# A change to a kernel

A Trainium2 kernel in Tile. Each change is traced through the code before it is run; then its result is given, and at the end why.

## The inputs

From the reference program:

~~~python
D_MODEL = 1024
BATCH = 1
SEQ = 1024
DEPTH = 2
GRID_W = 64
CTX_LEN = 256
N_MIXERS = 2
EPS = 1e-6
CHUNK = 128
A_WIDTH = 2 * D_MODEL
A_GROUPS = 8
A_GROUP_DIM = A_WIDTH // A_GROUPS
HEAD_DIM = 64
N_HEADS = D_MODEL // HEAD_DIM
N_KV_HEADS = 4
Q_PER_KV = N_HEADS // N_KV_HEADS
WINDOW = 128
BLOCK = 128
ROPE_THETA = 10000.0
N_FREQ = HEAD_DIM // 4
QKV_DIM = (N_HEADS + 2 * N_KV_HEADS) * HEAD_DIM
FFN_DIM = 2816
CONV_W = 3
N_LAYERS_A = (DEPTH + 1) // 2
N_LAYERS_B = DEPTH // 2
kernel_name = "hybrid_gmlp_swa_convglu_dit"
_drawn_inputs = setup_inputs
def setup_inputs(seed: int = 0) -> dict:
    key = jax.random.key(seed)
    ks = jax.random.split(key, 24)
    n = lambda k, shape: jax.random.normal(k, shape, jnp.float32)
    D, E, F = D_MODEL, A_WIDTH, FFN_DIM
    return {
        "x": n(ks[0], (BATCH, SEQ, D)),
        "c": n(ks[1], (BATCH, D)),
        "ctx": n(ks[2], (BATCH, CTX_LEN, D)),
        "c_ctx": n(ks[3], (D,)),
        "ada_w": n(ks[4], (DEPTH, D, 6 * D)) * (0.5 * D ** -0.5),
        "ada_b": n(ks[5], (DEPTH, 6 * D)) * 0.01,
        "norm_g": 1.0 + 0.05 * n(ks[6], (DEPTH, 4, D)),
        "a_w_in": n(ks[7], (N_LAYERS_A, D, 2 * E)) * D ** -0.5,
        "a_ln_g": 1.0 + 0.05 * n(ks[8], (N_LAYERS_A, E)),
        "a_ln_b": 0.02 * n(ks[9], (N_LAYERS_A, E)),
        "a_w_s": n(ks[10], (N_LAYERS_A, A_GROUPS, CHUNK, CHUNK)) * CHUNK ** -0.5,
        "a_b_s": 1.0 + 0.05 * n(ks[11], (N_LAYERS_A, A_GROUPS, CHUNK)),
        "a_w_out": n(ks[12], (N_LAYERS_A, E, D)) * E ** -0.5,
        "b_w_qkv": n(ks[13], (N_LAYERS_B, D, QKV_DIM)) * D ** -0.5,
        "b_b_qkv": 0.02 * n(ks[14], (N_LAYERS_B, QKV_DIM)),
        "b_sink": n(ks[15], (N_LAYERS_B, N_HEADS)),
        "b_w_o": n(ks[16], (N_LAYERS_B, N_HEADS * HEAD_DIM, D)) * (N_HEADS * HEAD_DIM) ** -0.5,
        "f_w_up": n(ks[17], (DEPTH, D, 2 * F)) * D ** -0.5,
        "f_conv_w": n(ks[18], (DEPTH, CONV_W, F)) * CONV_W ** -0.5,
        "f_conv_b": 0.02 * n(ks[19], (DEPTH, F)),
        "f_w_down": n(ks[20], (DEPTH, F, D)) * F ** -0.5,
    }
def setup_inputs(seed=0):
    import zlib
    import numpy as np
    out = dict(_drawn_inputs(seed))
    spreads = {}
    factors = {'a_ln_g': 5.141, 'a_ln_b': 8.0, 'a_b_s': 5.321, 'b_sink': 8.0, 'f_conv_b': 7.998}
    for name, (base, spread) in spreads.items():
        noise = np.random.default_rng([zlib.crc32(name.encode()), seed]).standard_normal(out[name].shape)
        drawn = base * np.exp(spread * noise) if base else spread * noise
        out[name] = __import__('jax').numpy.asarray(drawn.astype(out[name].dtype))
    for name, factor in factors.items():
        out[name] = (out[name] * factor).astype(out[name].dtype)
    return out
~~~

## The kernel

This version passes the check below.

~~~python
from contextlib import ExitStack
import numpy as np
import concourse.bass as bass
import concourse.tile as tile
from concourse import mybir
from concourse.masks import make_identity
from concourse._compat import with_exitstack
F32 = mybir.dt.float32
F32R = mybir.dt.float32r
AF = mybir.ActivationFunctionType
ALU = mybir.AluOpType
P = 128
D = 1024
KD = D // P
SEQ = 1024
CTX = 256
E = 2048
FFN = 2816
NF = FFN // P
EPS = 1e-6
BIG = 1.0e30
HD = 64
NH = 16
NKV = 4
FB = 4
@with_exitstack
def hybrid_kernel(
    ctx: ExitStack,
    tc: tile.TileContext,
    x_in, c_in, ctx_in, cctx_in, ada_w, ada_b, norm_g, w_in, ln_g, ln_b, w_s, b_s,
    w_out, w_qkv, b_qkv, sink_in, w_o, w_up, conv_w, conv_b, w_down, rope, out,
):
    nc = tc.nc
    V, S, G, T = nc.vector, nc.scalar, nc.gpsimd, nc.tensor
    const = ctx.enter_context(tc.tile_pool(name="const", bufs=1))
    sb = ctx.enter_context(tc.tile_pool(name="sb", bufs=1))
    ps = ctx.enter_context(tc.tile_pool(name="ps", bufs=1, space=bass.MemoryType.PSUM))
    dr = ctx.enter_context(tc.tile_pool(name="dr", bufs=1, space=bass.MemoryType.DRAM))
    uid = [0]
    def nm(s):
        uid[0] += 1
        return f"{s}_{uid[0]}"
    def t_raw():
        return sb.tile([P, 1024], F32, name=nm("raw"), tag="raw", bufs=3)
    def t_row(dt=F32, shape=(P, 1024)):
        return sb.tile(list(shape), dt, name=nm("row"), tag="row", bufs=7)
    def t_tmp(shape=(P, 648), dt=F32):
        return sb.tile(list(shape), dt, name=nm("tmp"), tag="tmp", bufs=8)
    def t_big(shape, dt=F32R):
        return sb.tile(list(shape), dt, name=nm("big"), tag="big", bufs=2)
    def t_act(shape=(P, 2, 644), dt=F32R):
        return sb.tile(list(shape), dt, name=nm("act"), tag="act", bufs=6)
    def t_y(shape=(P, 5, 1024), dt=F32):
        return sb.tile(list(shape), dt, name=nm("y"), tag="y", bufs=1)
    def t_acc():
        return sb.tile([P, 1024], F32, name=nm("acc"), tag="acc", bufs=2)
    def t_gate():
        return sb.tile([P, 1024], F32, name=nm("gate"), tag="gate", bufs=2)
    def t_sm(w=2):
        return sb.tile([P, w], F32, name=nm("sm"), tag="sm", bufs=24)
    def t_w(tag, dt=F32R, shape=(P, 1024)):
        return sb.tile(list(shape), dt, name=nm(tag), tag=tag, bufs=4)
    def psA(shape=(P, 2, 512)):
        return ps.tile(list(shape), F32, name=nm("psA"), tag="psA", bufs=2)
    def psB(shape=(P, 512)):
        return ps.tile(list(shape), F32, name=nm("psB"), tag="psB", bufs=4)
    def wsplit(dview, a):
        raw = t_raw()
        nc.sync.dma_start(raw.rearrange("p (a b) -> p a b", a=a), dview)
        hi, lo = t_w("wh"), t_w("wl")
        S.copy(hi, raw)
        V.tensor_sub(lo, raw, hi)
        return hi.rearrange("p (a b) -> p a b", a=a), lo.rearrange("p (a b) -> p a b", a=a)
    def w_cols(w, col):
        return wsplit(w[:, col:col + P].rearrange("(k p) n -> p k n", p=P), KD)
    def w_rows(w, row, col):
        return wsplit(w[row:row + 2 * P, col:col + 512].rearrange("(k p) n -> p k n", p=P), 2)
    def mm3(p, wh, wl, xh, xl, first, last):
        T.matmul(p, wh, xh, start=first, stop=False)
        T.matmul(p, wh, xl, start=False, stop=False)
        T.matmul(p, wl, xh, start=False, stop=last)
    vec = lambda v: v.rearrange("(k p) -> k p", p=P)
    def load_rows(dviews):
        R = sum(v.shape[0] for v in dviews)
        rows = t_tmp((P, P))
        o = 0
        for v in dviews:
            nc.sync.dma_start(rows[o:o + v.shape[0], :], v)
            o += v.shape[0]
        return rows, R
    def cols_of(rows, R, name):
        p = psB((P, P))
        T.transpose(out=p[:, :R], in_=rows[:R, :], identity=ident[:R, :R])
        cols = const.tile([P, R], F32, name=name)
        V.tensor_copy(cols, p[:, :R])
        return cols
    ident = const.tile([P, P], F32, name="ident")
    make_identity(nc, ident)
    ones = const.tile([P, P], F32, name="ones")
    G.memset(ones, 1.0)
    mhalf = const.tile([P, 1], F32, name="mhalf")
    G.memset(mhalf, -0.5)
    mone = const.tile([P, 2], F32, name="mone")
    G.memset(mone, -1.0)
    rstT = const.tile([P, 96], F32, name="rstT")
    modc = const.tile([P, 8, 2, 8], F32, name="modc")
    crows, cR = load_rows([vec(c_in[0]), vec(cctx_in)])
    adab, aR = load_rows([ada_b.rearrange("l (k p) -> (l k) p", p=P)])
    ngr, nR = load_rows([norm_g.rearrange("l i (k p) -> (l i k) p", p=P)])
    S.activation(crows[:cR, :], crows[:cR, :], AF.Silu)
    ccols = cols_of(crows, cR, "ccols")
    abcols = cols_of(adab, aR, "abcols")
    ngcols = cols_of(ngr, nR, "ngcols")
    slots = {}
    def mod_cols(l, m, s):
        if (l, m) not in slots:
            slots[(l, m)] = len(slots)
        return modc[:, slots[(l, m)], s, :]
    def finish_cols(l, m, s, p, ks):
        dst = mod_cols(l, m, s)[:, ks]
        V.tensor_tensor(out=dst, in0=p, in1=abcols[:, 48 * l + 8 * m:48 * l + 8 * m + 8][:, ks], op=ALU.add)
        if m in (1, 4):
            o = 32 * l + (0 if m == 1 else 16)
            V.scalar_tensor_tensor(out=dst, in0=dst, scalar=1.0, in1=ngcols[:, o:o + 8][:, ks],
                                   op0=ALU.add, op1=ALU.mult)
    def ada_steps(l, m, streams):
        accs = [t_acc() for _ in streams]
        for k in range(KD):
            raw = t_raw()
            nc.sync.dma_start(raw, ada_w[l, k * P:(k + 1) * P, m * D:(m + 1) * D])
            for s, acc in zip(streams, accs):
                cc = ccols[:, 8 * s + k:8 * s + k + 1]
                if k == 0:
                    V.tensor_scalar(out=acc, in0=raw, scalar1=cc, scalar2=None, op0=ALU.mult)
                else:
                    V.scalar_tensor_tensor(out=acc, in0=raw, scalar=cc, in1=acc, op0=ALU.mult, op1=ALU.add)
            yield
        if m in (2, 5):
            bb, ng = t_row(), t_row()
            nc.sync.dma_start(bb, ada_b[l, m * D:(m + 1) * D].partition_broadcast(P))
            nc.sync.dma_start(ng, norm_g[l, 1 if m == 2 else 3].partition_broadcast(P))
            for s, acc in zip(streams, accs):
                g = t_gate()
                for h in range(2):
                    hs = slice(h * 512, (h + 1) * 512)
                    p = psB()
                    T.matmul(p, ones, acc[:, hs], start=True, stop=True)
                    V.tensor_tensor(out=g[:, hs], in0=p, in1=bb[:, hs], op=ALU.add)
                V.tensor_tensor(out=g, in0=g, in1=ng, op=ALU.mult)
                gates[(l, m, s)] = g
        else:
            for s, acc in zip(streams, accs):
                p = psB()
                for k in range(KD):
                    T.matmul(p[:, k:k + 1], acc[:, k * P:(k + 1) * P], ones[:, 0:1], start=True, stop=True)
                finish_cols(l, m, s, p[:, 0:KD], slice(0, KD))
        yield
    gates = {}
    def chain(*gens):
        for g in gens:
            yield from g
    def step(gen, n=1):
        for _ in range(n):
            next(gen, None)
    xs = [None] + [dr.tile([10 * P, D], F32, name=f"xs{i}") for i in range(1, 4)]
    xT = [dr.tile([P, KD, 10 * P], F32, name=f"xT{i}") for i in range(4)]
    vscr = [dr.tile([5 * P, E], F32, name=f"vscr{i}") for i in range(2)]
    qscr = dr.tile([SEQ, 2 * D], F32, name="qscr")
    oscr = dr.tile([P, KD, 2, SEQ], F32, name="oscr")
    woscr = dr.tile([2, KD, P, 2, 512], F32, name="woscr")
    def src_row(stage, t):
        if stage == 0:
            return x_in[0, t * P:(t + 1) * P, :] if t < 8 else ctx_in[0, (t - 8) * P:(t - 7) * P, :]
        return xs[stage][t * P:(t + 1) * P, :]
    nrst = [0]
    def rstd_of(src):
        junk = t_tmp((P, 1024), mybir.dt.bfloat16)
        r = rstT[:, nrst[0]:nrst[0] + 1]
        nrst[0] += 1
        ss = t_sm(1)
        S.activation(junk, src, AF.Square, accum_out=ss)
        G.tensor_scalar(out=ss, in0=ss, scalar1=1.0 / D, scalar2=EPS, op0=ALU.mult, op1=ALU.add)
        G.tensor_tensor(out=r, in0=ss, in1=mhalf, op=ALU.pow)
        return r
    def normed(src, dst):
        r = rstd_of(src)
        G.tensor_scalar(out=dst, in0=src, scalar1=r, scalar2=0.0, op0=ALU.mult, op1=ALU.add)
    def flip(stage, t, xn):
        xt = t_row(shape=(P, KD, P))
        for q in range(2):
            p = psB((P, 4, P))
            for k in range(4):
                kk = 4 * q + k
                T.transpose(out=p[:, k, :], in_=xn[:, kk * P:(kk + 1) * P], identity=ident)
            S.copy(xt[:, 4 * q:4 * q + 4, :], p)
        S.dma_start(xT[stage][:, :, t * P:(t + 1) * P], xt)
        return xt
    def build(stage, l, mi, segs, zeros, W):
        hh, hl = t_big((P, KD, 648)), t_big((P, KD, 648))
        for k in range(KD):
            tm = t_tmp()
            for a, b in zeros:
                G.memset(tm[:, a:b], 0.0)
            for col, tok, n in segs:
                nc.sync.dma_start(tm[:, col:col + n], xT[stage][:, k, tok:tok + n])
            for col, tok, n in segs:
                s = 0 if tok < SEQ else 1
                V.tensor_scalar(out=tm[:, col:col + n], in0=tm[:, col:col + n],
                                scalar1=mod_cols(l, mi + 1, s)[:, k:k + 1], scalar2=mod_cols(l, mi, s)[:, k:k + 1],
                                op0=ALU.mult, op1=ALU.add)
            S.copy(hh[:, k, 0:W], tm[:, 0:W])
            V.tensor_sub(hl[:, k, 0:W], tm[:, 0:W], hh[:, k, 0:W])
        return hh, hl
    def halo(hb, xt, l, mi, c, col):
        tm = t_sm(KD)
        V.tensor_tensor(out=tm, in0=xt[:, :, c], in1=mod_cols(l, mi + 1, 0), op=ALU.mult)
        V.tensor_tensor(out=tm, in0=tm, in1=mod_cols(l, mi, 0), op=ALU.add)
        V.tensor_copy(hb[0][:, :, col], tm)
        V.tensor_sub(hb[1][:, :, col], tm, hb[0][:, :, col])
    def up_cols(p, w, hh, hl, c0, hw):
        wh, wl = w
        for k in range(KD):
            for i, (a, b) in enumerate(((wh, hh), (wh, hl), (wl, hh))):
                for h in range(2):
                    T.matmul(p[:, h, :hw], a[:, k, :], b[:, k, c0 + h * hw:c0 + (h + 1) * hw],
                             start=(k == 0 and i == 0), stop=(k == KD - 1 and i == 2))
    def wo_steps():
        for k in range(KD):
            raw = t_raw()
            nc.sync.dma_start(raw, w_o[0, k * P:(k + 1) * P, :])
            hi, lo = t_w("wh"), t_w("wl")
            S.copy(hi, raw)
            V.tensor_sub(lo, raw, hi)
            for z, (w, eng) in enumerate(((hi, S), (lo, G))):
                eng.dma_start(woscr[:, k, :, z, :].rearrange("h p n -> p h n"),
                              w.bitcast(F32).rearrange("p (h n) -> p h n", h=2))
            yield
    def post_norm(stage, t, y, gate, final=False, inplace=False):
        xr = t_row()
        nc.sync.dma_start(xr, src_row(stage, t))
        r = rstd_of(y)
        V.scalar_tensor_tensor(out=y, in0=y, scalar=r, in1=gate, op0=ALU.mult, op1=ALU.mult)
        V.tensor_tensor(out=xr, in0=xr, in1=y, op=ALU.add)
        if final:
            nc.sync.dma_start(out[0, t * P:(t + 1) * P, :], xr)
            return None
        xn = y if inplace else t_row()
        normed(xr, xn)
        S.dma_start(xs[stage + 1][t * P:(t + 1) * P, :], xr)
        return xn
    def down_group(w, f0, nf, acts, joff, y, first, order, last=None):
        units = {}
        def get(h, u):
            if (h, u) not in units:
                n = min(2, nf - 2 * u)
                units[(h, u)] = w_rows(w, (f0 + 2 * u) * P, h * 512)
            return units[(h, u)]
        def one(h, i):
            p = psB()
            j = joff[i]
            for f in range(nf):
                wh, wl = get(h, f // 2)
                ah, al = acts[f // 2]
                mm3(p, ah[:, f % 2, j:j + P], al[:, f % 2, j:j + P], wh[:, f % 2, :], wl[:, f % 2, :],
                    f == 0, f == nf - 1)
            yv = y[:, i, h * 512:(h + 1) * 512]
            if first:
                S.copy(yv, p)
            else:
                V.tensor_tensor(out=yv, in0=p, in1=yv, op=ALU.add)
        if last is None:
            for h in range(2):
                for i in order:
                    one(h, i)
        else:
            for n, i in enumerate(order):
                for h in range(2):
                    one(h, i)
                last(n, i)
    later = []
    def flushes():
        while later:
            later.pop(0)()
            yield
    def flush():
        for fn in later:
            fn()
        later.clear()
    def finisher(stage, tiles, y, gate, order, final, on_flip=None):
        xn = {}
        def do_flip(i):
            xt = flip(stage + 1, tiles[i], xn[i])
            if on_flip:
                on_flip(tiles[i], xt)
        def last(n, i):
            xn[i] = post_norm(stage, tiles[i], y[:, i, :], gate(tiles[i]), final)
            if final:
                return
            if n >= 2:
                do_flip(order[n - 2])
            if n == len(order) - 1:
                for m in order[-2:]:
                    later.append(lambda m=m: do_flip(m))
        return last
    LAT, MIX = [0, 1, 2, 3, 4], [5, 6, 7, 8, 9]
    hh0, hl0 = t_big((P, KD, 648)), t_big((P, KD, 648))
    xn0 = t_y()
    for i, t in enumerate(LAT):
        nc.sync.dma_start(xn0[:, i, :], src_row(0, t))
        normed(xn0[:, i, :], xn0[:, i, :])
    for qd in range(4):
        acc = t_acc()
        av = acc[:, 0:512].rearrange("p (s n) -> p s n", s=2)
        for kq in range(4):
            rv = t_act((P, 2, 2, 256), F32)
            for s in range(2):
                nc.sync.dma_start(
                    rv[:, :, s, :],
                    ada_w[0, kq * 256:(kq + 1) * 256, s * D + qd * 256:s * D + (qd + 1) * 256]
                    .rearrange("(k p) n -> p k n", p=P))
            for k in range(2):
                kk = 2 * kq + k
                cc = ccols[:, kk:kk + 1]
                if kk == 0:
                    V.tensor_scalar(out=av, in0=rv[:, k], scalar1=cc, scalar2=None, op0=ALU.mult)
                else:
                    V.scalar_tensor_tensor(out=av, in0=rv[:, k], scalar=cc, in1=av, op0=ALU.mult, op1=ALU.add)
        p = psB()
        for s in range(2):
            for k in range(2):
                T.matmul(p[:, 2 * s + k:2 * s + k + 1], av[:, s, k * P:(k + 1) * P], ones[:, 0:1],
                         start=True, stop=True)
        for s in range(2):
            finish_cols(0, s, 0, p[:, 2 * s:2 * s + 2], slice(2 * qd, 2 * qd + 2))
        for k in (2 * qd, 2 * qd + 1):
            pt = psA()
            for i in range(5):
                T.transpose(out=pt[:, i // 4, (i % 4) * P:(i % 4 + 1) * P], in_=xn0[:, i, k * P:(k + 1) * P],
                            identity=ident)
            tm = t_tmp()
            gg, sh = mod_cols(0, 1, 0)[:, k:k + 1], mod_cols(0, 0, 0)[:, k:k + 1]
            S.activation(tm[:, 0:512], pt[:, 0, :], AF.Identity, bias=sh, scale=gg)
            S.activation(tm[:, 512:640], pt[:, 1, 0:128], AF.Identity, bias=sh, scale=gg)
            S.copy(hh0[:, k, 0:640], tm[:, 0:640])
            V.tensor_sub(hl0[:, k, 0:640], tm[:, 0:640], hh0[:, k, 0:640])
    lnr, lR = load_rows([vec(ln_g[0]), vec(ln_b[0]), conv_b.rearrange("l (k p) -> (l k) p", p=P)])
    lncols = cols_of(lnr, lR, "lncols")
    lng, lnb = lncols[:, 0:16], lncols[:, 16:32]
    cbcols = [lncols[:, 32 + NF * l:32 + NF * (l + 1)] for l in range(2)]
    cwcols = []
    for l in range(2):
        r_, R_ = load_rows([conv_w[l].rearrange("i (k p) -> (i k) p", p=P)])
        cwcols.append(cols_of(r_, R_, f"cwcols{l}"))
    wsh, wsl = t_row(F32R), t_row(F32R)
    Bs = [t_row(shape=(P, 8, P)) for _ in range(2)]
    def prep_ws():
        wt = t_row()
        nc.sync.dma_start(wt.rearrange("p (g q) -> p g q", g=8), w_s[0].rearrange("g p q -> p g q"))
        wst = t_row()
        for q in range(2):
            p = psB((P, 4, P))
            for g in range(4):
                gi = 4 * q + g
                T.transpose(out=p[:, g, :], in_=wt[:, gi * P:(gi + 1) * P], identity=ident)
            qs = slice(512 * q, 512 * q + 512)
            V.tensor_copy(wst[:, qs], p.rearrange("p a b -> p (a b)"))
            S.copy(wsh[:, qs], wst[:, qs])
            V.tensor_sub(wsl[:, qs], wst[:, qs], wsh[:, qs])
        bb = t_row()
        nc.sync.dma_start(bb, b_s[0].rearrange("g p -> (g p)").partition_broadcast(P))
        for q in range(2):
            p = psB()
            T.matmul(p, ones, wst[:, 512 * q:512 * q + 512], start=True, stop=True)
            for g in range(4):
                gi = 4 * q + g
                for c in range(2):
                    f = 2 * gi + c
                    V.scalar_tensor_tensor(out=Bs[f // 8][:, f % 8, :], in0=p[:, g * P:(g + 1) * P],
                                           scalar=lnb[:, f:f + 1], in1=bb[:, gi * P:(gi + 1) * P],
                                           op0=ALU.mult, op1=ALU.add)
    def gmlp(si, hb, tiles, gate, extra, between, pre_last, on_flip=None):
        hh, hl = hb
        order = list(range(5))
        st = [t_sm(24) for _ in range(5)]
        for nb in range(4):
            pA = psA()
            pl = [psB() for _ in range(4)] + [pA[:, 0, :]]
            for u in range(4):
                wh, wl = w_rows(w_in[0], u * 256, E + nb * 512)
                for k in range(2):
                    kk = 2 * u + k
                    for i in range(5):
                        hs = slice(i * P, (i + 1) * P)
                        mm3(pl[i], hh[:, kk, hs], hl[:, kk, hs], wh[:, k, :], wl[:, k, :], kk == 0, kk == KD - 1)
                if nb > 0:
                    step(extra)
            for i in range(5):
                vt = t_tmp((P, 512))
                S.activation(vt, pl[i], AF.Gelu_apprx_tanh)
                V.bn_stats(out=st[i][:, nb * 6:(nb + 1) * 6], in_=vt)
                S.dma_start(vscr[si][i * P:(i + 1) * P, nb * 512:(nb + 1) * 512], vt)
            step(between)
        step(between, 9)
        rs, nmr = t_sm(5), t_sm(5)
        for i in range(5):
            mv = t_sm(2)
            V.bn_aggr(out=mv, in_=st[i].rearrange("p (a b) -> p a b", b=6))
            G.tensor_scalar(out=mv[:, 1:2], in0=mv[:, 1:2], scalar1=EPS, scalar2=None, op0=ALU.add)
            G.tensor_tensor(out=rs[:, i:i + 1], in0=mv[:, 1:2], in1=mhalf, op=ALU.pow)
            V.scalar_tensor_tensor(out=nmr[:, i:i + 1], in0=mv[:, 0:1], scalar=-1.0, in1=rs[:, i:i + 1],
                                   op0=ALU.mult, op1=ALU.mult)
        y = t_y()
        vn, us, acts = {}, {}, {}
        joff = [i * P for i in range(5)]
        def v_load(f):
            vs = t_tmp((P, 5, P))
            nc.sync.dma_start(vs, vscr[si][:, f * P:(f + 1) * P].rearrange("(i p) c -> p i c", p=P))
            for i in range(5):
                G.tensor_scalar(out=vs[:, i, :], in0=vs[:, i, :], scalar1=rs[:, i:i + 1],
                                scalar2=nmr[:, i:i + 1], op0=ALU.mult, op1=ALU.add)
            vh, vl = t_tmp((P, 5, P), F32R), t_tmp((P, 5, P), F32R)
            S.copy(vh, vs)
            V.tensor_sub(vl, vs, vh)
            vn[f] = (vh, vl)
        def u_part(f):
            w = w_cols(w_in[0], f * P)
            pu = psA()
            up_cols(pu, w, hh, hl, 0, 320)
            u = t_tmp((P, 2, 320))
            S.activation(u, pu[:, :, 0:320], AF.Gelu_apprx_tanh)
            us[f] = u.rearrange("p a b -> p (a b)")
        def s_part(f):
            vh, vl = vn.pop(f)
            uf = us.pop(f)
            psp = psA()
            gs = slice(f // 2 * P, (f // 2 + 1) * P)
            for i in range(5):
                mm3(psp[:, i // 4, (i % 4) * P:(i % 4 + 1) * P], vh[:, i, :], vl[:, i, :], wsh[:, gs], wsl[:, gs],
                    True, True)
            s = t_tmp((P, 5, P))
            Bf = Bs[f // 8][:, f % 8, :]
            V.scalar_tensor_tensor(out=s[:, 0:4, :], in0=psp[:, 0, :].rearrange("p (a b) -> p a b", a=4),
                                   scalar=lng[:, f:f + 1], in1=Bf.unsqueeze(1).to_broadcast([P, 4, P]),
                                   op0=ALU.mult, op1=ALU.add)
            V.scalar_tensor_tensor(out=s[:, 4, :], in0=psp[:, 1, 0:P],
                                   scalar=lng[:, f:f + 1], in1=Bf, op0=ALU.mult, op1=ALU.add)
            sf = s.rearrange("p a b -> p (a b)")
            V.tensor_tensor(out=sf, in0=sf, in1=uf, op=ALU.mult)
            if f % 2 == 0:
                acts[f // 2] = (t_act(), t_act())
            ah, al = acts[f // 2]
            S.copy(ah[:, f % 2, 0:640], sf)
            V.tensor_sub(al[:, f % 2, 0:640], sf, ah[:, f % 2, 0:640])
        def group(g, last=None):
            down_group(w_out[0], g * FB, FB, [acts[2 * g], acts[2 * g + 1]], joff, y, g == 0, order, last)
        u_part(0)
        v_load(0)
        for f in range(16):
            if f + 1 < 16:
                u_part(f + 1)
                v_load(f + 1)
            if f >= 5 and f % FB == 1:
                group(f // FB - 1)
            s_part(f)
            step(extra)
        pre_last()
        group(3, finisher(0, tiles, y, gate, order, False, on_flip))
    def ffn(l, stage, hb, W, nb, tiles, joff, gate, final, extra, pre_last, n_extra=1):
        hh, hl = hb
        hw, bw = W // 2, nb // 2
        order = list(range(len(tiles)))
        y = t_y()
        groups = [2, 4, 4, 4, 4, 4]
        pend = []
        f = 0
        cw = cwcols[l]
        def ab(f, fi, acts):
            wa = w_cols(w_up[l], f * P)
            pa = psA()
            up_cols(pa, wa, hh, hl, 0, hw)
            wb = w_cols(w_up[l], FFN + f * P)
            pb = psA()
            up_cols(pb, wb, hh, hl, 2, bw)
            a = t_tmp()
            S.copy(a[:, 0:W].rearrange("p (a b) -> p a b", a=2), pa[:, :, 0:hw])
            cv = t_tmp()
            c = cv[:, 0:nb]
            G.tensor_scalar(out=c, in0=a[:, 2:2 + nb], scalar1=cw[:, NF + f:NF + f + 1],
                            scalar2=cbcols[l][:, f:f + 1], op0=ALU.mult, op1=ALU.add)
            V.scalar_tensor_tensor(out=c, in0=a[:, 1:1 + nb], scalar=cw[:, f:f + 1], in1=c,
                                   op0=ALU.mult, op1=ALU.add)
            V.scalar_tensor_tensor(out=c, in0=a[:, 3:3 + nb], scalar=cw[:, 2 * NF + f:2 * NF + f + 1], in1=c,
                                   op0=ALU.mult, op1=ALU.add)
            S.activation(c, c, AF.Gelu_apprx_tanh)
            c2 = c.rearrange("p (a b) -> p a b", a=2)
            V.tensor_tensor(out=c2, in0=pb[:, :, 0:bw], in1=c2, op=ALU.mult)
            if fi % 2 == 0:
                acts.append((t_act(), t_act()))
            ah, al = acts[-1]
            S.copy(ah[:, fi % 2, 0:nb], c)
            V.tensor_sub(al[:, fi % 2, 0:nb], c, ah[:, fi % 2, 0:nb])
        for gi, gn in enumerate(groups):
            acts, f0 = [], f
            for fi in range(gn):
                ab(f, fi, acts)
                f += 1
                step(extra, n_extra)
                if fi == 0 and pend:
                    pend.pop()()
            if gi < len(groups) - 1:
                pend.append(lambda f0=f0, gn=gn, acts=acts, gi=gi:
                            down_group(w_down[l], f0, gn, acts, joff, y, gi == 0, order))
        pre_last()
        down_group(w_down[l], f0, gn, acts, joff, y, False, order,
                   finisher(stage, tiles, y, gate, order, final))
    hold = {}
    def gate_of(l, m):
        return lambda t: gates[(l, m, 0 if t < 8 else 1)]
    prep_ws()
    def flip0():
        for t in MIX:
            xr = t_row()
            nc.sync.dma_start(xr, src_row(0, t))
            normed(xr, xr)
            flip(0, t, xr)
            yield
    def pre_b0():
        hold["h"] = build(0, 0, 0, [(0, 5 * P, 3 * P), (3 * P, SEQ, 256)], [], 640)
    gmlp(0, (hh0, hl0), LAT, gate_of(0, 2),
         chain(ada_steps(0, 0, (1,)), ada_steps(0, 1, (1,)), ada_steps(0, 2, (0, 1))), flip0(), pre_b0)
    def pre_f0a():
        hold["h"] = build(1, 0, 3, [(2, 0, 640)], [(0, 2), (642, 644)], 644)
    def on5(t, xt):
        if t == 5:
            halo(hold["h"], xt, 0, 3, 0, 642)
    gmlp(1, hold["h"], MIX, gate_of(0, 2), chain(ada_steps(0, 3, (0, 1)), ada_steps(0, 4, (0, 1))),
         flushes(), pre_f0a, on5)
    def pre_f0b():
        hold["h2"] = build(1, 0, 3, [(1, 639, 385), (388, SEQ, 256)], [(0, 1), (386, 388), (644, 648)], 648)
    flush_at = []
    ffn_a = hold["h"]
    def fl(gen):
        for i, _ in enumerate(gen):
            if i == 0:
                flush()
            yield
    ffn(0, 1, ffn_a, 644, 640, LAT, [i * P for i in range(5)], gate_of(0, 5), False,
        fl(chain(ada_steps(0, 5, (0, 1)), ada_steps(1, 0, (0, 1)))), pre_f0b)
    def pre_qa():
        hold["h"] = build(2, 1, 0, [(0, 0, 640)], [], 640)
    ffn(0, 1, hold["h2"], 648, 644, MIX, [0, 128, 256, 386, 514], gate_of(0, 5), False,
        fl(chain(ada_steps(1, 1, (0, 1)), ada_steps(1, 3, (0,)), ada_steps(1, 4, (0,)), wo_steps())), pre_qa, 2)
    rp = t_row(shape=(P, 8, P))
    nc.sync.dma_start(rp, rope.rearrange("(t p) c -> p t c", p=P))
    bqk = t_row()
    nc.sync.dma_start(bqk, b_qkv[0, 0:1024].partition_broadcast(P))
    bkv = t_tmp((P, 512))
    nc.sync.dma_start(bkv, b_qkv[0, 1024:1536].partition_broadcast(P))
    kst = [t_act((P, 5, 256), F32) for _ in range(2)]
    VV = t_y((P, 10, NKV, P), F32R)
    def rope_apply(dst, src, t, nh, scaled):
        o = 64 if scaled else 0
        Cb = rp[:, t, o:o + 32].unsqueeze(1).to_broadcast([P, nh, 32])
        Sb = rp[:, t, o + 32:o + 64].unsqueeze(1).to_broadcast([P, nh, 32])
        sv = src.rearrange("p (h j d) -> p h j d", j=2, d=32)
        dv = dst.rearrange("p (h j d) -> p h j d", j=2, d=32)
        w1 = t_tmp((P, 2, nh, 32))
        V.tensor_tensor(out=w1[:, 0], in0=sv[:, :, 1, :], in1=Sb, op=ALU.mult)
        V.tensor_tensor(out=w1[:, 1], in0=sv[:, :, 0, :], in1=Sb, op=ALU.mult)
        for j in range(2):
            V.tensor_tensor(out=dv[:, :, j, :], in0=sv[:, :, j, :], in1=Cb, op=ALU.mult)
        V.tensor_tensor(out=dv[:, :, 0, :], in0=dv[:, :, 0, :], in1=w1[:, 0], op=ALU.subtract)
        V.tensor_tensor(out=dv[:, :, 1, :], in0=dv[:, :, 1, :], in1=w1[:, 1], op=ALU.add)
    kdup = {}
    def prep_k(t, kd=None):
        if kd is None:
            kd = t_tmp((P, NKV, 2, HD))
        kv = kst[t // 5][:, t % 5, :].rearrange("p (h d) -> p h d", h=NKV)
        for j in range(2):
            G.tensor_copy(kd[:, :, j, :], kv)
        kdup[t] = kd
    def qkv(hb, tiles, extra, hooks):
        hh, hl = hb
        for bi, blk in enumerate((2, 0, 1)):
            idx = [i for i in range(5) if blk == 2 or tiles[i] < 8]
            pA = psA() if len(idx) > 4 else None
            pl = [psB() if n < 4 else pA[:, 0, :] for n in range(len(idx))]
            for u in range(4):
                wh, wl = w_rows(w_qkv[0], u * 256, blk * 512)
                for k in range(2):
                    kk = 2 * u + k
                    for n, i in enumerate(idx):
                        hs = slice(i * P, (i + 1) * P)
                        mm3(pl[n], hh[:, kk, hs], hl[:, kk, hs], wh[:, k, :], wl[:, k, :], kk == 0, kk == KD - 1)
                step(extra)
            ws = []
            for n, i in enumerate(idx):
                w = t_tmp((P, 512))
                S.copy(w, pl[n])
                ws.append(w)
            if bi in hooks:
                hooks[bi]()
            for n, i in enumerate(idx):
                t = tiles[i]
                w = ws[n]
                if blk == 2:
                    V.tensor_tensor(out=w, in0=w, in1=bkv, op=ALU.add)
                    kd = kst[t // 5][:, t % 5, :]
                    if t < 8:
                        rope_apply(kd, w[:, 0:256], t, NKV, False)
                    else:
                        V.tensor_copy(kd, w[:, 0:256])
                    vv = w[:, 256:512].rearrange("p (h d) -> p h d", h=NKV)
                    S.copy(VV[:, t, :, 0:HD], vv)
                    V.tensor_sub(VV[:, t, :, HD:P], vv, VV[:, t, :, 0:HD])
                else:
                    V.tensor_tensor(out=w, in0=w, in1=bqk[:, blk * 512:(blk + 1) * 512], op=ALU.add)
                    qo = t_tmp((P, 512))
                    rope_apply(qo, w, t, 8, True)
                    qv = qo.rearrange("p (h d) -> p h d", h=8)
                    qq = t_row(F32R, (P, 8, 2, HD))
                    S.copy(qq[:, :, 0, :], qv)
                    V.tensor_sub(qq[:, :, 1, :], qv, qq[:, :, 0, :])
                    S.dma_start(qscr[t * P:(t + 1) * P, blk * 1024:(blk + 1) * 1024],
                                qq.rearrange("p a b c -> p (a b c)").bitcast(F32))
    g1gen = ada_steps(1, 2, (0,))
    def pre_qb():
        hold["qb"] = build(2, 1, 0, [(0, 5 * P, 3 * P), (3 * P, SEQ, 256)], [], 640)
    def pre_att():
        step(g1gen, 20)
        for pair in ((8, 9), (0, 1)):
            ka = t_acc().rearrange("p (t h j d) -> p t h j d", t=2, h=NKV, j=2)
            for n, t in enumerate(pair):
                prep_k(t, ka[:, n])
    qkv(hold["h"], LAT, g1gen, {0: flush, 2: pre_qb})
    qkv(hold["qb"], MIX, g1gen, {1: pre_att})
    KH, KL = t_big((P, NKV, 1280)), t_big((P, NKV, 1280))
    mask = const.tile([P, 640], F32, name="mask")
    G.memset(mask, 0.0)
    G.affine_select(out=mask[:, 0:384], in_=mask[:, 0:384], compare_op=ALU.is_ge, fill=BIG, base=0,
                    pattern=[[1, 384]], channel_multiplier=-1)
    G.affine_select(out=mask[:, 0:384], in_=mask[:, 0:384], compare_op=ALU.is_ge, fill=BIG, base=256,
                    pattern=[[-1, 384]], channel_multiplier=1)
    snk = const.tile([P, NH], F32, name="snk")
    nc.sync.dma_start(snk, sink_in[0].partition_broadcast(P))
    nsnk = const.tile([P, NH], F32, name="nsnk")
    V.tensor_scalar(out=nsnk, in0=snk, scalar1=-1.0, scalar2=None, op0=ALU.mult)
    def build_k(t):
        p = psB((P, NKV, P))
        kd = kdup.pop(t)
        for g in range(NKV):
            T.transpose(out=p[:, g, :], in_=kd[:, g].rearrange("p a b -> p (a b)"), identity=ident)
        cs = slice(t * P, (t + 1) * P)
        S.copy(KH[:, :, cs], p)
        V.tensor_sub(KL[:, :, cs], p, KH[:, :, cs])
    geo = []
    for j in range(8):
        k0, k1 = max(j - 1, 0), min(j + 1, 7)
        geo.append((k0, list(range(k0, k1 + 1)) + [8, 9]))
    qrows, qst, at = {}, {}, {}
    def q_load(j, b):
        qr = t_row()
        nc.sync.dma_start(qr, qscr[j * P:(j + 1) * P, b * 1024:(b + 1) * 1024])
        qrows[(j, b)] = qr
    def q_prep(j, g):
        pq = psB((P, 4, P))
        qr = qrows[(j, g // 2)]
        for h in range(4):
            c = (4 * (g % 2) + h) * P
            T.transpose(out=pq[:, h, :], in_=qr[:, c:c + P], identity=ident)
        qs = t_tmp((P, 4, P), F32R)
        S.copy(qs, pq)
        qst[(j, g)] = qs
    def att_a(j, g, pr):
        k0, kts = geo[j]
        NL, NK = (len(kts) - 2) * P, len(kts) * P
        mk_ = mask[:, (k0 - j + 1) * P:(k0 - j + 1) * P + NL]
        h0 = 4 * g + 2 * pr
        qs = qst[(j, g)]
        sl = psA()
        sc = psB((P, 2, 256))
        for h in range(2):
            lh = qs[:, 2 * pr + h, :]
            T.matmul(sl[:, h, 0:NL], lh, KH[:, g, k0 * P:k0 * P + NL], start=True, stop=False)
            T.matmul(sl[:, h, 0:NL], lh, KL[:, g, k0 * P:k0 * P + NL], start=False, stop=True)
            T.matmul(sc[:, h, :], lh, KH[:, g, 1024:1280], start=True, stop=False)
            T.matmul(sc[:, h, :], lh, KL[:, g, 1024:1280], start=False, stop=True)
        mx, es, dn = t_sm(4), t_sm(2), t_sm(2)
        Pt = [t_tmp((P, 640)), t_w("wl", F32, (P, 640))]
        for h in range(2):
            V.tensor_tensor_reduce(out=Pt[h][:, 0:NL], in0=sl[:, h, 0:NL], in1=mk_, scale=1.0,
                                   scalar=nsnk[:, h0 + h:h0 + h + 1], op0=ALU.add, op1=ALU.min,
                                   accum_out=mx[:, 2 + h:3 + h])
            V.tensor_tensor_reduce(out=Pt[h][:, NL:NK], in0=sc[:, h, :], in1=mask[:, 384:640], scale=1.0,
                                   scalar=mx[:, 2 + h:3 + h], op0=ALU.add, op1=ALU.min, accum_out=mx[:, h:h + 1])
        G.tensor_tensor(out=es, in0=snk[:, h0:h0 + 2], in1=mx[:, 0:2], op=ALU.add)
        for h in range(2):
            S.activation(Pt[h][:, 0:NK], Pt[h][:, 0:NK], AF.Exp, bias=mx[:, h:h + 1], scale=-1.0,
                         accum_out=dn[:, h:h + 1])
        S.activation(es, es, AF.Exp)
        G.tensor_tensor(out=dn, in0=dn, in1=es, op=ALU.add)
        V.reciprocal(out=dn, in_=dn)
        for h in range(2):
            G.tensor_scalar(out=Pt[h][:, 0:NK], in0=Pt[h][:, 0:NK], scalar1=dn[:, h:h + 1], scalar2=0.0,
                            op0=ALU.mult, op1=ALU.add)
        at[(j, g, pr)] = Pt
    def att_b(j, g, pr):
        nk = len(geo[j][1])
        Pt = at[(j, g, pr)]
        PTh, PTl = t_act((P, 5, 2, P)), t_act((P, 5, 2, P))
        for a in range(0, nk, 2):
            n = min(2, nk - a)
            pt = psB((P, 2, 2, P))
            for b in range(n):
                for h in range(2):
                    T.transpose(out=pt[:, b, h, :], in_=Pt[h][:, (a + b) * P:(a + b + 1) * P], identity=ident)
            S.copy(PTh[:, a:a + n], pt[:, 0:n])
            V.tensor_sub(PTl[:, a:a + n], pt[:, 0:n], PTh[:, a:a + n])
        at[(j, g, pr)] = (PTh, PTl)
    orow = {}
    def att_c(j, g, pr):
        kts = geo[j][1]
        nk = len(kts)
        if j not in orow:
            orow[j] = t_row(shape=(P, KD, P))
        o = orow[j]
        PTh, PTl = at.pop((j, g, pr))
        po = psB((P, 2, P))
        for a in range(nk):
            lv = VV[:, kts[a], g, :]
            T.matmul(po, lv, PTh[:, a], start=(a == 0), stop=False)
            T.matmul(po, lv, PTl[:, a], start=False, stop=(a == nk - 1))
        ol = t_tmp((P, 2, P))
        S.copy(ol[0:HD], po[HD:P])
        for h in range(2):
            V.tensor_tensor(out=o[h * HD:(h + 1) * HD, 2 * g + pr, :], in0=po[0:HD, h, :], in1=ol[0:HD, h, :],
                            op=ALU.add)
        if g == 3 and pr == 1:
            oh, ol_ = t_row(F32R, (P, KD, P)), t_row(F32R, (P, KD, P))
            S.copy(oh, o)
            V.tensor_sub(ol_, o, oh)
            cs = slice(j * P, (j + 1) * P)
            S.dma_start(oscr[:, :, 0, cs], oh.bitcast(F32))
            G.dma_start(oscr[:, :, 1, cs], ol_.bitcast(F32))
    queue = []
    def o_steps(b, onf=None, small=False):
        tiles = [2 * b, 2 * b + 1]
        ys = [t_acc(), t_acc()]
        for h in range(2):
            pacc = [psB(), psB()] if small else psA()
            pacc = pacc if small else [pacc[:, 0, :], pacc[:, 1, :]]
            oc = None
            for k in range(KD):
                w = t_w("wh", F32R, (P, 2, 512))
                nc.sync.dma_start(w.bitcast(F32), woscr[h, k])
                if k % 2 == 0:
                    oc = sb.tile([P, 2, 2, 256], F32R, name=nm("oc"), tag="raw", bufs=3)
                    nc.sync.dma_start(oc.bitcast(F32), oscr[:, k:k + 2, :, b * 256:(b + 1) * 256])
                for i in range(2):
                    hs = slice(i * P, (i + 1) * P)
                    mm3(pacc[i], oc[:, k % 2, 0, hs], oc[:, k % 2, 1, hs], w[:, 0], w[:, 1],
                        k == 0, k == KD - 1)
                yield
            for i in range(2):
                S.copy(ys[i][:, h * 512:(h + 1) * 512], pacc[i])
        for i in range(2):
            xn = post_norm(2, tiles[i], ys[i], gates[(1, 2, 0)], inplace=True)
            queue.append([3, lambda t=tiles[i], xn=xn: flip_on(t, xn)])
        yield
    def flip_on(t, xn):
        xt = flip(3, t, xn)
        if t == 4:
            halo(hold["f1a"], xt, 1, 3, 0, 514)
    def drain(force=False):
        for q in queue:
            q[0] -= 1
        while queue and (force or queue[0][0] <= 0):
            queue.pop(0)[1]()
    for t in (8, 9, 0, 1):
        build_k(t)
    q_load(0, 0)
    q_load(0, 1)
    pairs = [(j, g, pr) for j in range(8) for g in range(4) for pr in range(2)]
    LB, LC, LO = 2, 3, 2
    og = chain(*[o_steps(b) for b in range(3)])
    q_prep(0, 0)
    n_pairs = len(pairs)
    for i in range(n_pairs + LC):
        if i < n_pairs:
            j, g, pr = pairs[i]
            if j < 7 and pr == 1 and g in (1, 3):
                q_load(j + 1, g // 2)
            if pr == 1 and i + 1 < n_pairs:
                q_prep(*pairs[i + 1][:2])
            att_a(j, g, pr)
            if j + 2 < 8:
                if g == 0 and pr == 1:
                    prep_k(j + 2)
                if g == 2 and pr == 0:
                    build_k(j + 2)
        if LB <= i < n_pairs + LB:
            att_b(*pairs[i - LB])
        if LC <= i:
            att_c(*pairs[i - LC])
        if i >= 15 + LC + LO:
            step(og)
        drain()
        if i == n_pairs - 1:
            hold["f1a"] = build(3, 1, 3, [(2, 0, 512)], [(0, 2), (514, 516)], 516)
    for _ in range(80):
        drain()
        if next(og, 0) == 0:
            break
    while queue:
        drain()
    def late():
        for _ in o_steps(3, small=True):
            yield
        for _ in range(5):
            drain()
            yield
    def pre_f1b():
        hold["h"] = build(3, 1, 3, [(1, 511, 513)], [(0, 1), (514, 516)], 516)
    ffn(1, 3, hold["f1a"], 516, 512, [0, 1, 2, 3], [i * P for i in range(4)], gate_of(1, 5), True,
        chain(late(), ada_steps(1, 5, (0,))), pre_f1b, 2)
    ffn(1, 3, hold["h"], 516, 512, [4, 5, 6, 7], [i * P for i in range(4)], gate_of(1, 5), True,
        iter(()), lambda: None)
_INS = ['x', 'c', 'ctx', 'c_ctx', 'ada_w', 'ada_b', 'norm_g', 'a_w_in', 'a_ln_g', 'a_ln_b', 'a_w_s', 'a_b_s',
        'a_w_out', 'b_w_qkv', 'b_b_qkv', 'b_sink', 'b_w_o', 'f_w_up', 'f_conv_w', 'f_conv_b', 'f_w_down']
_OUTS = [((1, 1024, 1024), 'float32')]
def _rope_table():
    n_freq = HD // 4
    pos = np.arange(SEQ)
    inv = (np.float32(10000.0) ** (-(np.arange(n_freq, dtype=np.float32) / np.float32(n_freq)))).astype(np.float32)
    row = (pos // 64).astype(np.float32)
    col = (pos % 64).astype(np.float32)
    ang = np.concatenate([row[:, None] * inv, col[:, None] * inv], axis=-1).astype(np.float32)
    cos, sin = np.cos(ang), np.sin(ang)
    sc = np.float32(-(HD ** -0.5))
    return np.ascontiguousarray(np.concatenate([cos, sin, cos * sc, sin * sc], axis=-1).astype(np.float32))
def kernel(**inputs):
    import numpy as _np
    import concourse.bacc as _bacc
    import concourse.tile as _tile
    from concourse import mybir as _mybir
    from concourse.bass_utils import run_bass_kernel_spmd as _run
    nc = _bacc.Bacc("TRN2", target_bir_lowering=False, num_devices=1)
    arrays, args = {}, []
    data = {name: _np.ascontiguousarray(inputs[name]) for name in _INS}
    data["rope"] = _rope_table()
    for name in _INS + ["rope"]:
        a = data[name]
        arrays[f"in_{name}_dram"] = a
        args.append(nc.dram_tensor(f"in_{name}_dram", a.shape, _mybir.dt.from_np(a.dtype), kind="ExternalInput").ap())
    for i, (shape, dtype) in enumerate(_OUTS):
        dt = _mybir.dt.from_np(_np.dtype(dtype))
        args.append(nc.dram_tensor(f"out_{i}_dram", shape, dt, kind="ExternalOutput").ap())
    with _tile.TileContext(nc) as tc:
        hybrid_kernel(tc, *args)
    r = _run(nc, [arrays], core_ids=[0])
    got = tuple(r.results[0][f"out_{i}_dram"] for i in range(len(_OUTS)))
    return got[0]
~~~

## The check

Each version is built for the chip and then run in the instruction-level simulator with its race detector on. The run must end, and the outputs must be finite and agree with the reference within bounds. A version can fail by a data race, a semaphore race, a deadlock, NaN or inf, wrong values, a read of memory that it has not written, or a refusal by the build. The simulator fills memory that was never written with NaN and refuses most reads of bytes that still belong to an earlier tile. Tile gives a tile its slot at its first write; tiles of one tag take their slots in the order in which the code first writes them, while other ready work may be reordered; a deadlock over slots is found when the kernel is built.

## Change 1, to the kernel above

~~~diff
--- before.py
+++ after.py
@@ -235,12 +235,12 @@
                 eng.dma_start(woscr[:, k, :, z, :].rearrange("h p n -> p h n"),
                               w.bitcast(F32).rearrange("p (h n) -> p h n", h=2))
             yield
-    def post_norm(stage, t, y, gate, final=False, inplace=False):
+    def post_norm(stage, t, y, gate, final=False, inplace=False, eng=V):
         xr = t_row()
         nc.sync.dma_start(xr, src_row(stage, t))
         r = rstd_of(y)
         V.scalar_tensor_tensor(out=y, in0=y, scalar=r, in1=gate, op0=ALU.mult, op1=ALU.mult)
-        V.tensor_tensor(out=xr, in0=xr, in1=y, op=ALU.add)
+        eng.tensor_tensor(out=xr, in0=xr, in1=y, op=ALU.add)
         if final:
             nc.sync.dma_start(out[0, t * P:(t + 1) * P, :], xr)
             return None
@@ -293,7 +293,7 @@
             if on_flip:
                 on_flip(tiles[i], xt)
         def last(n, i):
-            xn[i] = post_norm(stage, tiles[i], y[:, i, :], gate(tiles[i]), final)
+            xn[i] = post_norm(stage, tiles[i], y[:, i, :], gate(tiles[i]), final, eng=V if final or n == 0 else G)
             if final:
                 return
             if n >= 2:
@@ -307,19 +307,23 @@
     xn0 = t_y()
     for i, t in enumerate(LAT):
         nc.sync.dma_start(xn0[:, i, :], src_row(0, t))
-        normed(xn0[:, i, :], xn0[:, i, :])
-    for qd in range(4):
+        r = rstd_of(xn0[:, i, :])
+        V.tensor_scalar(out=xn0[:, i, :], in0=xn0[:, i, :], scalar1=r, scalar2=None, op0=ALU.mult)
+    k0 = 0
+    for nk in (1, 1, 2, 2, 2):
+        wd = nk * P
         acc = t_acc()
-        av = acc[:, 0:512].rearrange("p (s n) -> p s n", s=2)
-        for kq in range(4):
-            rv = t_act((P, 2, 2, 256), F32)
+        av = acc[:, 0:2 * wd].rearrange("p (s n) -> p s n", s=2)
+        kc = 4 // nk
+        for kq in range(KD // kc):
+            rv = t_act((P, kc, 2, wd), F32)
             for s in range(2):
                 nc.sync.dma_start(
                     rv[:, :, s, :],
-                    ada_w[0, kq * 256:(kq + 1) * 256, s * D + qd * 256:s * D + (qd + 1) * 256]
+                    ada_w[0, kq * kc * P:(kq + 1) * kc * P, s * D + k0 * P:s * D + k0 * P + wd]
                     .rearrange("(k p) n -> p k n", p=P))
-            for k in range(2):
-                kk = 2 * kq + k
+            for k in range(kc):
+                kk = kc * kq + k
                 cc = ccols[:, kk:kk + 1]
                 if kk == 0:
                     V.tensor_scalar(out=av, in0=rv[:, k], scalar1=cc, scalar2=None, op0=ALU.mult)
@@ -327,12 +331,12 @@
                     V.scalar_tensor_tensor(out=av, in0=rv[:, k], scalar=cc, in1=av, op0=ALU.mult, op1=ALU.add)
         p = psB()
         for s in range(2):
-            for k in range(2):
+            for k in range(nk):
                 T.matmul(p[:, 2 * s + k:2 * s + k + 1], av[:, s, k * P:(k + 1) * P], ones[:, 0:1],
                          start=True, stop=True)
         for s in range(2):
-            finish_cols(0, s, 0, p[:, 2 * s:2 * s + 2], slice(2 * qd, 2 * qd + 2))
-        for k in (2 * qd, 2 * qd + 1):
+            finish_cols(0, s, 0, p[:, 2 * s:2 * s + nk], slice(k0, k0 + nk))
+        for k in range(k0, k0 + nk):
             pt = psA()
             for i in range(5):
                 T.transpose(out=pt[:, i // 4, (i % 4) * P:(i % 4 + 1) * P], in_=xn0[:, i, k * P:(k + 1) * P],
@@ -343,6 +347,7 @@
             S.activation(tm[:, 512:640], pt[:, 1, 0:128], AF.Identity, bias=sh, scale=gg)
             S.copy(hh0[:, k, 0:640], tm[:, 0:640])
             V.tensor_sub(hl0[:, k, 0:640], tm[:, 0:640], hh0[:, k, 0:640])
+        k0 += nk
     lnr, lR = load_rows([vec(ln_g[0]), vec(ln_b[0]), conv_b.rearrange("l (k p) -> (l k) p", p=P)])
     lncols = cols_of(lnr, lR, "lncols")
     lng, lnb = lncols[:, 0:16], lncols[:, 16:32]
@@ -451,16 +456,19 @@
             ah, al = acts[f // 2]
             S.copy(ah[:, f % 2, 0:640], sf)
             V.tensor_sub(al[:, f % 2, 0:640], sf, ah[:, f % 2, 0:640])
+        groups = [(0, 2), (2, 4), (6, 4), (10, 6)]
         def group(g, last=None):
-            down_group(w_out[0], g * FB, FB, [acts[2 * g], acts[2 * g + 1]], joff, y, g == 0, order, last)
+            f0, n = groups[g]
+            down_group(w_out[0], f0, n, [acts[m] for m in range(f0 // 2, (f0 + n) // 2)], joff, y, g == 0, order,
+                       last)
         u_part(0)
         v_load(0)
         for f in range(16):
             if f + 1 < 16:
                 u_part(f + 1)
                 v_load(f + 1)
-            if f >= 5 and f % FB == 1:
-                group(f // FB - 1)
+            if f in (3, 7, 11):
+                group((f - 3) // 4)
             s_part(f)
             step(extra)
         pre_last()
@@ -470,7 +478,7 @@
         hw, bw = W // 2, nb // 2
         order = list(range(len(tiles)))
         y = t_y()
-        groups = [2, 4, 4, 4, 4, 4]
+        groups = [4, 4, 4, 4, 6]
         pend = []
         f = 0
         cw = cwcols[l]
@@ -746,20 +754,30 @@
     def o_steps(b, onf=None, small=False):
         tiles = [2 * b, 2 * b + 1]
         ys = [t_acc(), t_acc()]
+        wts, ocs = {}, {}
+        def load(i):
+            if i >= 2 * KD:
+                return
+            h, k = divmod(i, KD)
+            w = t_w("wh", F32R, (P, 2, 512))
+            nc.sync.dma_start(w.bitcast(F32), woscr[h, k])
+            wts[i] = w
+            if k % 2 == 0:
+                oc = sb.tile([P, 2, 2, 256], F32R, name=nm("oc"), tag="raw", bufs=3)
+                nc.sync.dma_start(oc.bitcast(F32), oscr[:, k:k + 2, :, b * 256:(b + 1) * 256])
+                ocs[i] = ocs[i + 1] = oc
+        load(0)
+        load(1)
+        yield
         for h in range(2):
             pacc = [psB(), psB()] if small else psA()
             pacc = pacc if small else [pacc[:, 0, :], pacc[:, 1, :]]
-            oc = None
             for k in range(KD):
-                w = t_w("wh", F32R, (P, 2, 512))
-                nc.sync.dma_start(w.bitcast(F32), woscr[h, k])
-                if k % 2 == 0:
-                    oc = sb.tile([P, 2, 2, 256], F32R, name=nm("oc"), tag="raw", bufs=3)
-                    nc.sync.dma_start(oc.bitcast(F32), oscr[:, k:k + 2, :, b * 256:(b + 1) * 256])
+                load(h * KD + k + 2)
+                w, oc = wts.pop(h * KD + k), ocs[h * KD + k]
                 for i in range(2):
                     hs = slice(i * P, (i + 1) * P)
-                    mm3(pacc[i], oc[:, k % 2, 0, hs], oc[:, k % 2, 1, hs], w[:, 0], w[:, 1],
-                        k == 0, k == KD - 1)
+                    mm3(pacc[i], oc[:, k % 2, 0, hs], oc[:, k % 2, 1, hs], w[:, 0], w[:, 1], k == 0, k == KD - 1)
                 yield
             for i in range(2):
                 S.copy(ys[i][:, h * 512:(h + 1) * 512], pacc[i])
~~~

### Trace

1. The diff, hunk by hunk.
 - `post_norm` gains `eng=V`, which selects the engine of `xr = xr + y`.
 - `finisher.last` passes `G` for n ≥ 1 of non-final stages.
 - The start code scales `xn0` on `V` instead of through `normed`. The `qd` loop becomes `for nk in (1, 1, 2, 2, 2)` with `k0`, `wd` and `kc` (tags act, acc, psB, psA, tmp).
 - `gmlp` groups become `[(0, 2), (2, 4), (6, 4), (10, 6)]`, called at f in (3, 7, 11) (tags act, wh, wl, psB).
 - `ffn` groups become `[4, 4, 4, 4, 6]` (same tags).
 - `o_steps` loads two units ahead through `load` (tags wh, raw) and gains one yield.

2. Engine choice. Is the new `G` add legal? `xr` is a row tile and `y[:, i, :]` is a slice of the y tile, both in SBUF. The Trainium skill's PSUM page forbids GpSimd only on PSUM, and neither operand is there. `V` is bound at the top of the kernel, before the default `eng=V` is evaluated. The writer of `y` is still the `scalar_tensor_tensor` on `V`, and Tile tracks that dependency across engines. This closes.

3. Start loop. For nk=1: wd=128, kc=4, `KD // kc` = 2 trips, and `rv` is (128, 4, 2, 128), which is 1024 words. For nk=2: wd=256, kc=2, 4 trips, also 1024 words. Both fit the act slot of 2·644 = 1288 words.
 - First trip: k0=0, rows 0..511 and then 512..1023, columns 0..127 for s=0 and 1024..1151 for s=1; kk runs 0..3 and then 4..7.
 - Middle trip (third value): k0=2, columns 256..511. Last: k0=6, columns 768..1023.
 - The sum 1+1+2+2+2 = 8 covers KD.
 - The p columns written are 2s and, for nk=2, 2s+1; `finish_cols` reads `2*s:2*s + nk`, exactly those. For nk=1, columns 1 and 3 are neither written nor read.
 - Each `mod_cols` column k is written before the activation that reads it as bias or scale.
 
 Nothing remains open here. The `tensor_scalar` by `r` on `V` computes the same product as before.

4. The act tag in `gmlp` (6 slots, two tiles per pair of f). Does a pair ever need a slot that no earlier reader frees?
 - Pairs 0, 1, 2 open at f=0, 2, 4. `group(0)` at f=3 reads pair 0, written by `s_part(0)` and `s_part(1)`. Pair 3 at f=6 reuses its slots.
 - `group(1)` at f=7 reads pairs 1 and 2 (f 2..5), freeing them for pairs 4 (f=8) and 5 (f=10).
 - `group(2)` at f=11 reads pairs 3 and 4, freeing them for pairs 6 and 7.
 - `group(3)` reads pairs 5, 6, 7, all written by f=15.
 
 The sums 2+4+4+6 = 16 match the 16 f values, and `g == 0` still makes the first write of y. On the act tag the schedule fits.

5. The wh and wl tags in `group(3)`. `t_w` has `bufs=4`. `group(3, finisher(...))` passes `last`, so `down_group` takes the branch
 `for n, i in enumerate(order): for h in range(2): one(h, i)`.
 `get(h, u)` caches in `units`, so each unit's hi and lo tiles are loaded once and read again for every i. With nf=6, u runs 0, 1, 2 for each h: six units, six wh tiles and six wl tiles. The former nf=4 gave u 0, 1 for two h: four units, equal to `bufs=4`. Question: can the fifth unit get a slot?

6. Run by hand, i=0.
 - h=0: units (0,0), (0,1), (0,2) take wh slots 1..3 and the same in wl, once earlier users of the tag have finished.
 - h=1: unit (1,0) takes slot 4. At f=2, `get(1, 1)` calls `w_rows`, whose `S.copy(hi, raw)` is the first write of a fifth wh tile. It needs a slot from one of the four tiles held.
 - Unit (0,0)'s last reader is `one(0, 4)`, the h=0 matmuls of the last i. Units (0,1) and (0,2) likewise end there, and (1,0) ends in `one(1, 4)`.
 
 So unit (1,1) waits for matmuls of i=4, while `one(1, 0)` waits for unit (1,1).

7. Could reordering of ready work escape this? Suppose the scheduler moves `one(0, 1)`, `one(0, 2)` and so on ahead of the blocked part of `one(1, 0)`.
 - Each `one` takes a psB tile, psB has 4 slots, and tiles of one tag are first written in code order.
 - `one(1, 0)` keeps its psB slot, since its sum is unfinished; `one(1, 1)` and `one(1, 2)` may start on unit (1,0) and are then stuck as well.
 - After n=2, `last` calls `do_flip(order[0])`, whose `flip` takes a psB tile first written by a transpose of `xn[0]`. That tensor comes from `post_norm` of tile 0, which reads both halves of `y[:, 0, :]`, and the second half is written only after `one(1, 0)` ends.
 - The psB tiles of `one(0, 3)` and `one(0, 4)` come later in the tag's order than that flip, so they cannot be first written.
 
 Hence `one(0, 4)` cannot run, units (0,0) to (0,2) are not released, and unit (1,1) gets no slot. Nothing outside this cycle holds those tiles: all four live wh tiles belong to this call. Every schedule meets it.

8. Same shape in `ffn`: groups sum to 4·4+6 = 22 = NF, and the last group of 6 goes through `finisher` again, so six units against four slots recur. The middle groups use the branch with h outermost, where only the units of one h stay live (at most 2), so they pass. The act count there fits: two pending pairs plus one new one at fi=0, then `pend.pop()()` frees two before fi=2.

9. `o_steps`. `load(0)`, `load(1)`, then `load(h * KD + k + 2)`: at most three w tiles live out of four and two oc tiles out of three. `ocs[i + 1]` covers odd k; indices stop at 16. `woscr[h, k]` and `oscr` are addressed as before, with `divmod(i, 8)`. For b=0, the first loads come at i = 20, when `att_c` handles pair 17, after tiles 0 and 1 have been written by pair 15; tile 1's stores precede in code. This closes.

10. Weighing. The engine swap, the uneven start loop, the act slots and the prefetch hold up. The six cached weight units in the last groups exceed the four wh and wl slots, with every held slot read again after the blocked load. The first occurrence is `group(3)` of the first `gmlp`, certain on any order, and a cycle over slots is detected at build. The forecast is a deadlock before any value is computed.

Verdict before the run: it deadlocks (chance of passing: 3 in 100).

### Result

The version deadlocked.

~~~text
DeadlockException: Deadlock detected!
Tile wh_509_3362 (needed by I-3364, InstTensorCopy from kernel.py::71) is waiting for a slot of tag 'wh' of pool 'sb' (bufs=4); all of that tag's slots are held by wh_496_3312, wh_499_3324, wh_502_3336, wh_506_3350.
Tile raw_574_3718 (needed by I-3719, InstDMACopy from kernel.py::69) is waiting for a slot of tag 'raw' of pool 'sb' (bufs=3); all of that tag's slots are held by raw_508_3360, raw_511_3372, raw_571_3682.
If the tiles on a line above must be live at the same time, raise bufs= for their tag or give some of them another tag.
  line 876, in kernel: with _tile.TileContext(nc) as tc:
~~~

## Trying a fix

Steps 5 to 7 found this fault. `wh_496_3312`, `wh_499_3324`, `wh_502_3336` and `wh_506_3350` are the four cached units, and `wh_509_3362`, needed by I-3364, is the fifth, refused by bufs=4; `raw_508_3360` waits behind it. Step 8 names the same slip in `ffn`. Splitting inside `down_group` mends both.

~~~diff
--- before.py
+++ after.py
@@ -250,4 +250,8 @@
         return xn
     def down_group(w, f0, nf, acts, joff, y, first, order, last=None):
+        if last is not None and nf > FB:
+            n0 = nf - FB
+            down_group(w, f0, n0, acts[:n0 // 2], joff, y, first, order)
+            f0, nf, acts, first = f0 + n0, FB, acts[n0 // 2:], False
         units = {}
         def get(h, u):
~~~

Each final group of six becomes two blocks added into `y` with h outermost, one unit live, then four blocks in the finishing order, whose four units match bufs=4. Rows and act pairs advance together by two blocks and one pair. No tile grows. The three act pairs still fill their six slots. In the late `ffn` the prefetch holds two wh tiles beside two group units, exactly four, which leaves some risk, as does code never reached before. Chance of passing: 88 in 100.

The patched version passed the check.

The run confirms that `down_group` builds and gives right values with finishing calls of at most four blocks, in the simulator only, as it was not run on a chip. Both `gmlp` and `ffn` reach this branch through the one function, so no printed place is left. Given up is the six-block sum in one PSUM tile: each final group now adds into `y` twice. The other hunks passed together; no run tested one alone.

## Why change 1 failed

The rule, from `bufs=4` and the build's own message: tiles that must be live together may not exceed their tag's slots. With `i` outermost, each unit cached by `get` stays needed until the last `i`, for both values of `h`, so the count is two times `nf / 2`. Before the change the finishing groups had `nf` of 4, which makes four units for four slots. The wider group alone broke that equality.

On a chip. The build stops while the instructions are being ordered, so no program exists and nothing reaches a chip.

The trace in hindsight. Steps 5 and 6 decided it and hold: the count of cached units and the block at unit (1,1). Step 7's reordering argument agrees with the deadlock found. Step 8's second site has the same form; the failing build does not name it, and the patch covers it, since both go through `down_group`. The act slots, the start loop, the engine swap and the prefetch stay in the patched version, which passed, so those closures stand in the simulator.

To carry over. When a change enlarges a group whose tiles are cached across an outer loop, count the tiles that stay needed until the last trip in each loop order and compare with `bufs` of their tag, the branch taken only by the last group included.
